# A change to a kernel

A Trainium2 kernel in raw Bass. Each change is traced through the code before it is run; then its result is given, and at the end why.

## The inputs

From the reference program:

~~~python
D_MODEL = 1024
BATCH = 1
SEQ = 512
DEPTH = 1
MEM_LEN = 256
ROPE_THETA = 10000.0
EPS = 1e-6
Q_BLOCK = 128
DSA_HEADS = 8
DSA_HEAD_DIM = 64
IDX_HEADS = 8
IDX_DIM = 64
TOPK_MAX = 256
MLA_HEADS = 8
MLA_NOPE = 64
MLA_ROPE = 32
MLA_QK = MLA_NOPE + MLA_ROPE
MLA_V = 64
MLA_Q_RANK = 256
MLA_KV_RANK = 128
MEM_HEADS = 4
MEM_HEAD_DIM = 64
N_GROUPS = 4
EXPERTS_PER_GROUP = 4
N_EXPERTS = N_GROUPS * EXPERTS_PER_GROUP
TOPK_IN_GROUP = 2
D_EXPERT = 256
DSA_WIDTH = DSA_HEADS * DSA_HEAD_DIM
MLA_WIDTH = MLA_HEADS * MLA_V
IN_SIZES = (DSA_WIDTH, DSA_HEAD_DIM, DSA_HEAD_DIM, IDX_HEADS * IDX_DIM, IDX_DIM, IDX_HEADS,
            MLA_Q_RANK, MLA_KV_RANK, MLA_ROPE, D_MODEL, D_MODEL)
IN_OFFSETS = tuple(int(v) for v in np.cumsum(IN_SIZES)[:-1])
N_IN = int(sum(IN_SIZES))
DEPTH_2 = 2
HEAD_DIM = 64
ROPE_DIM = HEAD_DIM // 4
ROPE_THETA_2 = 500000.0
FOX_HEADS = D_MODEL // (2 * HEAD_DIM)
NSA_HEADS = D_MODEL // (2 * HEAD_DIM)
NSA_KV_GROUPS = 2
CMP_BLOCK = 32
def setup_inputs(seed=0):
    out = dict(first_inputs(seed))
    for name, value in second_inputs(seed + 1).items():
        if name != "x":
            out[name + "_2"] = value
    return out
def setup_inputs(seed=0):
    import zlib
    import numpy as np
    out = dict(_drawn_inputs(seed))
    spreads = {}
    factors = {'dsa_q_norm_g': 8.0,
     'dsa_k_norm_g': 5.503,
     'mla_cq_norm_g': 7.129,
     'mla_ckv_norm_g': 7.236,
     'mla_q_norm_g': 8.0,
     'mla_k_norm_g': 7.876,
     'mem_x_norm_g': 5.473,
     'mem_q_norm_g': 7.843,
     'mem_k_norm_g': 8.0,
     'ev_cmp_pos_k_2': 200.0,
     'ev_cmp_pos_v_2': 78.064,
     'od_lambda_2': 8.0,
     'od_subln_g_2': 200.0,
     'moe_norm_g': 7.529,
     'moe_expert_bias': 8.0,
     'sandwich_g_2': 3.141,
     'mem_norm_g_2': 20.501}
    for name, (base, spread) in spreads.items():
        noise = np.random.default_rng([zlib.crc32(name.encode()), seed]).standard_normal(out[name].shape)
        drawn = base * np.exp(spread * noise) if base else spread * noise
        out[name] = __import__('jax').numpy.asarray(drawn.astype(out[name].dtype))
    for name, factor in factors.items():
        out[name] = (out[name] * factor).astype(out[name].dtype)
    return out
~~~

## The kernel

This version passes the check below. Parts that the changes do not touch are left out, as marked.

~~~python
import math
from collections import deque
from contextlib import ExitStack
import numpy as np
import concourse.bass as bass
import concourse.mybir as mybir
from concourse.alu_op_type import AluOpType as ALU
F32 = mybir.dt.float32
F32R = mybir.dt.float32r
I32 = mybir.dt.int32
ACT = mybir.ActivationFunctionType
AX = mybir.AxisListType.X
T = 512
NQ = 4
D = 1024
DC = 8
EPS = 1e-6
NEG = -1e30
LOWEST = -3e38
LAM_INIT = 0.8 - 0.6 * math.exp(-0.3)
# ... lines 21 to 27 stand in the diff
NTA = 4
NTD = 2
NBANK = 7
AMID = 2
NSA = 3
NSD = 4
A_Q, A_K, A_V, A_IQ, A_IK, A_IW, A_CQ, A_CKV, A_KPE, A_GD, A_GM = (
    0, 512, 576, 640, 1152, 1216, 1224, 1480, 1608, 1640, 2664)
(E_FQ, E_FK, E_FV, E_FL, E_NQ, E_KC, E_VC, E_KS, E_VS, E_KW, E_VW, E_GL) = (
    0, 512, 1024, 1536, 1544, 2056, 2184, 2312, 2440, 2568, 2696, 2824)
def cols(a, b):
    return tuple(range(a, b))
SPREAD = (*range(8), *range(16, 40), *range(8, 16), *range(40, 64))
def spread_cols(a, b):
    return tuple(h + k for h in range(a, b, 64) for k in SPREAD)
def chunked(v):
    return np.ascontiguousarray(v.reshape(-1, 128).T)
def column(*parts):
    out = np.zeros((128, 1), np.float32)
    at = 0
    for p in parts:
        if isinstance(p, int):
            at += p
            continue
        out[at:at + len(p), 0] = p
        at += len(p)
    return out
SMALL = [
    ("g_attn", 8, lambda a: chunked(a["attn_norm_g"][0])),
    ("g_q", 1, lambda a: column(a["dsa_q_norm_g"][0], a["dsa_q_norm_g"][0])),
    ("g_k", 1, lambda a: column(a["dsa_k_norm_g"][0], a["dsa_k_norm_g"][0])),
    ("g_cq", 2, lambda a: chunked(a["mla_cq_norm_g"][0])),
    ("g_ckv", 1, lambda a: chunked(a["mla_ckv_norm_g"][0])),
    ("g_mqn", 1, lambda a: column(*[a["mla_q_norm_g"][0][0:64]] * 2)),
    ("g_mqr", 1, lambda a: column(*[a["mla_q_norm_g"][0][64:96]] * 4)),
    ("g_mkn", 1, lambda a: column(*[a["mla_k_norm_g"][0][0:64]] * 2)),
    ("g_mk", 1, lambda a: column(a["mla_k_norm_g"][0])),
    ("g_memx", 8, lambda a: chunked(a["mem_x_norm_g"][0])),
    ("g_mem", 8, lambda a: chunked(a["mem_norm_g"][0])),
    ("g_memq", 1, lambda a: column(a["mem_q_norm_g"][0], a["mem_q_norm_g"][0])),
    ("g_memk", 1, lambda a: column(a["mem_k_norm_g"][0], a["mem_k_norm_g"][0])),
    ("g_moe", 8, lambda a: chunked(a["moe_norm_g"][0])),
    ("w_router", 160, lambda a: np.concatenate([a["moe_w_group"][0], a["moe_w_expert"][0]], axis=1)
        .reshape(8, 128, 20).transpose(1, 0, 2).reshape(128, 160)),
    ("e_bias", 16, lambda a: np.broadcast_to(a["moe_expert_bias"][0], (128, 16))),
    ("sand", 96, lambda a: np.concatenate([chunked(a["sandwich_g_2"][l, j]) for l in range(2) for j in range(6)], axis=1)),
    ("g_mem2", 16, lambda a: np.concatenate([chunked(a["mem_norm_g_2"][l]) for l in range(2)], axis=1)),
    ("f_bias", 1, lambda a: column(*[a["ev_fox_fbias_2"][0]] * 2, 48, *[a["ev_fox_fbias_2"][0]] * 2)),
    ("pos_k", 32, lambda a: np.concatenate([a["ev_cmp_pos_k_2"][0].T[SPREAD, :]] * 2, axis=0)),
    ("pos_v", 32, lambda a: np.concatenate([a["ev_cmp_pos_v_2"][0].T] * 2, axis=0)),
    ("w2_k", 64, lambda a: a["ev_cmp_w2_k_2"][0][:, SPREAD]),
    ("w2_v", 64, lambda a: a["ev_cmp_w2_v_2"][0]),
    ("lambda", 256, lambda a: np.broadcast_to(a["od_lambda_2"][0].reshape(256), (128, 256))),
    ("g_sub", 1, lambda a: chunked(a["od_subln_g_2"][0])),
]
SMALL_AT = {}
NSMALL = 0
for _name, _n, _ in SMALL:
    SMALL_AT[_name] = (NSMALL, _n)
    NSMALL += _n
def rotation(n, heads, half):
    m = np.zeros((128, 128), np.float32)
    for h0 in range(0, n, heads):
        for i in range(half):
            m[h0 + half + i, h0 + i] = -1.0
            m[h0 + i, h0 + half + i] = 1.0
    return m
def shape_constants():
    ident = np.eye(128, dtype=np.float32)
    blk = np.zeros((128, 128), np.float32)
    blk[:64, :64] = 1.0
    blk[64:, 64:] = 1.0
    blk4 = np.zeros((128, 4), np.float32)
    blk4[np.arange(128), np.arange(128) // 32] = 1.0
    tri = np.zeros((128, 512), np.float32)
    k = np.arange(128)
    tri[:, 384:] = np.where(k[None, :] <= k[:, None], 0.0, NEG)
    q = np.arange(T).reshape(NQ, 128)
    cmp_end = np.arange(NCMP) * 16 + 31
    cm = np.where(cmp_end[None, None, :] <= q.T[:, :, None], 0.0, NEG).astype(np.float32)
# ... lines 108 to 143 left out
class Plan:
# ... lines 145 to 154 left out
    def tables(self):
# ... lines 156 to 160 left out
        self.at_raw, self.raw_before = rotation_of([RAW_X if r else RAW for r in self.routed])
        halves = [m for m in range(self.n_tiles) if self.split[m]]
        slots, before = rotation_of([HALVES_X if self.routed[m] else HALVES for m in halves])
        self.half = dict(zip(halves, slots))
        self.before = {m: None if b is None else halves[b] for m, b in zip(halves, before)}
# ... lines 166 to 172 left out
    def reachable(self, n, m):
        half, raw = self.before.get(n), self.raw_before[n]
        if self.routed[n] and m < self.first_routed:
            return False
        return (half is None or half < m) and (raw is None or self.split[raw] or raw < m)
def rotation_of(sizes):
    users, slots, before = {}, [], []
# ... lines 180 to 182 left out
        before.append(users.get(i))
        users[i] = n
    return slots, before
class Side:
    def __init__(self, name, plan, e, pools=()):
        self.name, self.plan, self.e = name, plan, e
        self.count, self.seen, self.last = {}, {}, None
        self.pools = {p: deque((i, ()) for i in range(n)) for p, n in pools}
        self.next_split, self.next_block, self.steps = 0, 0, 0
        self.beside = iter(())
    def done(self, *key):
        if not key:
            self.steps += 1
            key = ("step", self.name, self.steps)
        name = f"{SAME.get(key[0], key[0])}_{self.name}"
        self.count[name] = self.count.get(name, 0) + 1
        self.plan.at[key] = (name, self.count[name])
        self.last = key
        return self.plan.sem(name), 1
    def landing(self, name, *key):
        self.count[name] = self.count.get(name, 0) + 16
        self.plan.at[key] = (name, self.count[name])
        self.last = key
        return self.plan.sem(name), 16
    def alias(self, *key):
        if self.last in self.plan.at:
            self.plan.at[key] = self.plan.at[self.last]
    def wait_ge(self, *key):
        key = key or self.last
        if key not in self.plan.at:
            assert self.plan.dry, key
            return
        name, value = self.plan.at[key]
        if value > self.seen.get(name, 0):
            self.seen[name] = value
            self.e.wait_ge(self.plan.sem(name), value)
    def take(self, pool, *key):
        i, after = self.pools[pool].popleft()
        for k in after:
            self.wait_ge(*k)
        self.plan.slot[key] = i
        return i
    def give(self, pool, key, *after):
        self.pools[pool].append((self.plan.slot[key], after))
    def give_next(self, pool, key, *after):
        self.pools[pool].appendleft((self.plan.slot[key], after))
    def set_apart(self, pool, other, n):
        self.pools[other] = deque(self.pools[pool].popleft() for _ in range(n))
    def put_back(self, pool, other):
        self.pools[pool].extend(self.pools.pop(other))
    def tick(self, n=1):
        for _ in range(n):
            next(self.beside, None)
    def flush(self):
        for _ in self.beside:
            pass
def bc(ap, n):
    return ap.unsqueeze(2).broadcast_to([ap.shape[0], ap.shape[1], n])
def by_tile(ap, n):
    return ap.rearrange("p (i m) -> p i m", i=n)
class Kernel:
    def __init__(self, nc, ctx, dram):
        self.nc, self.dram = nc, dram
        self.plan = Plan(nc, ctx)
        def sb(name, shape, dt=F32):
            return ctx.enter_context(nc.sbuf_tensor(name, shape, dt))
        self.xT = sb("xT", [128, DC, T])
        with ExitStack() as own:
            self.hh = own.enter_context(nc.sbuf_tensor("hh", [128, DC, T], F32R))
        self.S_h = sb("S_h", [128, DC, T])
        with ExitStack() as own:
            self.hl = own.enter_context(nc.sbuf_tensor("hl", [128, DC, T], F32R))
        self.S_l = sb("S_l", [128, DC, T])
        self.raw = sb("raw", [128, RAW, 1024])
        self.wh = sb("wh", [128, HALVES, 1024], F32R)
        self.wl = sb("wl", [128, HALVES, 1024], F32R)
        with ExitStack() as own:
            self.act = own.enter_context(nc.sbuf_tensor("act", [128, 32, T], F32R))
            self.Y = own.enter_context(nc.sbuf_tensor("Y", [128, DC, T], F32))
            self.wr = own.enter_context(nc.sbuf_tensor("wr", [128, 2, 160], F32R))
# ... lines 263 to 269 stand in the diff
            self.rows = ob("rows", [128, NQ * ROW])
            self.Xb = ob("Xb", [128, 2, ROW])
            self.aT = ob("aT", [128, 2, 2, 2, 128], F32R)
            self.acts = ob("acts", [128, 2, 256])
            self.below = ob("below", [128, 128])
            self.identr = ob("identr", [128, 128], F32R)
        self.area = sb("area", [128, 24, T])
        self.S = sb("Sb", [128, 2, NQ, T])
        self.PT = sb("PT", [128, NQ, T])
        self.PTf = self.PT[:, :, :].rearrange("p a b -> p (a b)")
        self.O = sb("O", [128, NQ, T])
        self.sel = sb("sel", [128, 3, T])
        self.tab = sb("tab", [128, 4, T])
        self.ta = sb("ta", [128, NTA, T])
        self.td = sb("td", [128, NTD, T])
        self.small = sb("small", [128, NSMALL])
        self.const = sb("const", [128, NCONST])
        self.R = sb("R", [128, T])
        self.rt = sb("rt", [128, NQ])
        self.et = sb("et", [128, NQ])
        self.stat = sb("stat", [128, NSA + NSD, 32])
        self.mis = sb("mis", [128, 512])
        self.banks = [ctx.enter_context(nc.psum_tensor(f"ps{i}", [128, T], F32))[:, :] for i in range(8)]
        self.ACC = self.banks[NBANK]
        self.ident, self.ones, self.blk = self.cs("ident"), self.cs("ones"), self.cs("blk")
        self.eps = self.cs("eps")
    def sm(self, name, j=0, n=1, rows=slice(0, 128)):
        a = SMALL_AT[name][0] + j
        return self.small[rows, a:a + n]
    def cs(self, name, j=0, n=None, rows=slice(0, 128)):
        a, w = CONST_AT[name]
# ... lines 301 to 306 stand in the diff
        return (self.wh[:, i, :], self.wl[:, i, :]) if i < HALVES else (self.wh_x[:, i - HALVES, :],
                                                                       self.wl_x[:, i - HALVES, :])
    def bank(self, *key):
        return self.banks[self.plan.slot.get(key, 0)]
    def tan(self, *key):
        return self.ta[:, self.plan.slot.get(key, 0), :]
    def tdn(self, *key):
        return self.td[:, self.plan.slot.get(key, 0), :]
    def st_a(self, *key):
        return self.stat[:, self.plan.slot.get(key, 0), :]
    def st_d(self, *key):
        return self.stat[:, NSA + self.plan.slot.get(key, 0), :]
    def h(self, st):
        return [(self.hh[:, k, :], self.hl[:, k, :], [("hi", st, k), ("lo", st, k)]) for k in range(DC)]
    def parts(self, hi, lo, n, *key):
        return [(self.act[:, hi + c, :], self.act[:, lo + c, :], [("hi", *key, c), ("lo", *key, c)]) for c in range(n)]
    def tri(self, i):
        return self.cs("tri", 384 - 128 * i, 128 * (i + 1))
def weights_sp(K, me):
    plan, at, group = K.plan, 0, {}
# ... lines 327 to 333 stand in the diff
            me.wait_ge("wl", b)
        else:
            me.wait_ge("wused", b)
        if plan.routed[m]:
            g, n = plan.routed[m]
            if g >= 4 and g not in group and not plan.dry:
                me.wait_ge("route", "groups")
                group[g] = me.e.value_load(K.group_of[0:1, g - 4:g - 3], min_val=0, max_val=3)
            src = K.dram["d_moe"][g % 4, n, :, :]
            if g in group:
                src = K.dram["d_moe"][bass.ds(group[g], 1), n:n + 1, :, :].rearrange("a b p c -> (a b p) c")
# ... lines 345 to 351 stand in the diff
        split_to(K, me, K.plan.reach[K.plan.tile[key] if key else 0])
def split_to(K, me, last):
    plan = K.plan
    while me.next_split <= last:
        m = me.next_split
        me.next_split += 1
        if not plan.split[m]:
            continue
        raw, (hi, lo) = K.raw_tile(m), K.halves(m)
        if me.name == "act":
            me.wait_ge("raw", m)
            free_half(K, me, m)
            me.e.activation(hi, raw, ACT.Copy).then_inc(*me.done("wh", m))
        elif me.name == ("pool" if (m % 2 or m in plan.low_pool) and not plan.routed[m] else "dve"):
            me.wait_ge("raw", m)
            free_half(K, me, m)
            me.wait_ge("wh", m)
            me.e.tensor_tensor(lo, raw, hi.bitcast(F32), ALU.subtract).then_inc(*me.done("wl", m))
def free_half(K, me, m):
    if K.plan.before[m] is not None:
        me.wait_ge("wused", K.plan.before[m])
    elif K.plan.half[m] >= HALVES:
        me.wait_ge("end", "pe", ("matt", "mem0"))
def block(K, me, split, key):
    plan = K.plan
    if plan.dry:
        while plan.blocks and len(plan.blocks) % 8 and plan.blocks[-1][0] != split:
            plan.blocks.append((plan.blocks[-1][0], None))
        plan.blocks.append((split, key))
        return len(plan.blocks) - 1
    while plan.blocks[me.next_block] != (split, key):
        me.next_block += 1
    me.next_block += 1
    return me.next_block - 1
def padded(K, b):
    end = b + 1
    while end % 8 and end < len(K.plan.blocks) and K.plan.blocks[end][1] is None:
        end += 1
    return end % 8 == 0 or end == len(K.plan.blocks)
def raw_of(K, tile):
    return K.raw[:, 0, :] if K.plan.dry else K.raw_tile(tile)
def halves_of_tile(K, tile):
    return (K.wh[:, 0, :], K.wl[:, 0, :]) if K.plan.dry else K.halves(tile)
def keep_warm(K, me, key, bank):
    for _ in range(K.warm.get(key, 0)):
        me.e.matmul(bank[:, 0:128], K.ones, K.ones, start=True, stop=True)
def linear(K, me, key, name, layer, columns, src, m=128, n=T, row0=0, after=None, pool="ps", amid=None):
    bank = K.banks[me.take(pool, *key)]
    keep_warm(K, me, key, bank)
    for k, (hi, lo, ready) in enumerate(src):
        b = block(K, me, lo is not None, (name, layer, row0 + 128 * k, columns))
        tile, c = b // 8, slice(b % 8 * 128, b % 8 * 128 + m)
        last, end = k == len(src) - 1, padded(K, b) and not K.plan.dry
        for r in ready:
            me.wait_ge(*r)
        if lo is None:
            me.wait_ge("raw", tile)
            mm = me.e.matmul(bank[0:m, 0:n], raw_of(K, tile)[:, c], hi, start=k == 0, stop=last)
        else:
            me.wait_ge("wh", tile)
            me.wait_ge("wl", tile)
            wh, wl = halves_of_tile(K, tile)
            me.e.matmul(bank[0:m, 0:n], wh[:, c], hi, start=k == 0, stop=False)
            me.e.matmul(bank[0:m, 0:n], wh[:, c], lo, start=False, stop=False)
            mm = me.e.matmul(bank[0:m, 0:n], wl[:, c], hi, start=False, stop=last)
        if end:
            mm.then_inc(*me.done("wused", tile))
        if amid and k == AMID:
            norm_spread_pe(K, me, amid)
        if last:
            K.plan.tile[key] = tile
            if end:
                me.alias(*key)
            else:
                mm.then_inc(*me.done("mm", *key))
                me.alias(*key)
    if after is not None:
        me.give(pool, key, *after)
    return bank
def linear_group(K, me, specs, src, norm=None):
# ... lines 432 to 434 left out
    for k, (hi, lo, ready) in enumerate(src):
# ... lines 436 to 454 left out
        for bank, (b, end), (key, name, layer, columns, m) in zip(banks, blocks, specs):
# ... lines 456 to 460 left out
            elif last:
# ... lines 462 to 465 left out
def column_sums(K, me, acc, sq, key, first, last, rows=128, ncol=T, nh=1):
# ... lines 467 to 476 left out
def spread_root(K, me, key, s, inv, after, rows=128, ncol=T, nh=1):
# ... lines 478 to 490 left out
LAST_ADDED = {"n0": 3, "n1": 6, "n2": 6, "n3": 6, "n5": 5, "n6": 6, "n8": 5, ("y", "x4"): 6, ("y", "x7"): 6,
              ("y", ("ffn", 0)): 5, ("y", ("ffn", 1)): 5, ("y", "x5"): 5, ("y", "x8"): 5, "n4": 3, "n7": 3}
def summed_tiles(st):
# ... lines 494 to 497 left out
    return [7, 0] if st in ("n3", "n6") else [0, 7]
def tile_sum(st, k):
    return ("ss", st) if k == summed_tiles(st)[-1] else ("ssk", st, k)
def squares_act(K, me, st, k, src, *ready):
# ... lines 502 to 507 left out
    elif k:
# ... lines 509 to 520 left out
    order = summed_tiles(st)
# ... lines 522 to 534 left out
def root_act(K, me, st, acc, summed, width, ncol=T, nh=1):
# ... lines 536 to 538 left out
    me.e.activation(s, summed_columns(acc, ncol, nh), ACT.Sqrt, bias=K.eps, scale=1.0 / width).then_inc(*me.done("root", st))
    me.give("sa", ("stat", st), ("bc", st))
def root_dve(K, me, st, ncol=T, nh=1):
# ... lines 542 to 544 left out
def chunk_act(K, me, st, k, *ready):
# ... lines 546 to 548 left out
    if st != "n0":
        me.wait_ge("hfree", st)
# ... lines 551 to 621 left out
def heads_pe(K, me, st, weight, src, items, norm, group, done=False, values=None):
# ... lines 623 to 639 left out
    if own_norm:
# ... lines 641 to 644 left out
        elif not values:
# ... lines 646 to 665 left out
def heads_act(K, me, st, items, norm, group, done=False, lag=2):
# ... lines 667 to 692 left out
def scaled_var_dve(K, me, st, acc, norm, width, nh=1):
# ... lines 694 to 704 left out
def scaled_root_act(K, me, st, nh=1, late=None):
# ... lines 706 to 729 left out
def heads_dve(K, me, st, items, norm, group, done=False, lag=2, hold=0):
# ... lines 731 to 734 left out
    for step in range(n_ + 3):
# ... lines 736 to 739 left out
        if 0 <= n < n_:
# ... lines 741 to 755 left out
            elif it["norm"]:
# ... lines 757 to 771 left out
def heads_pool(K, me, st, items, lag=2):
# ... lines 773 to 780 left out
def values_turn_pe(K, me, st, items, n, ntile, pool="ps"):
# ... lines 782 to 788 left out
def values_pe(K, me, st, items, ntile=NQ, ticks=0):
# ... lines 790 to 806 left out
def values_act(K, me, st, items, ntile=NQ, ticks=0):
# ... lines 808 to 815 left out
def values_out_dve(K, me, st, items, n, ntile, norm=None):
    m = items[n]["m"]
    dst, src = items[n]["dst"], by_tile(K.bank("turn", st, n)[:, 0:m * ntile], ntile)
# ... lines 819 to 831 left out
def values_dve(K, me, st, items, ntile=NQ, ticks=0, norm=None):
# ... lines 833 to 840 left out
def values_pool(K, me, st, items, ticks=0):
# ... lines 842 to 896 left out
def turned_at(K, a, it, p, h, pk):
# ... lines 898 to 900 left out
    elif h == 0:
        at = (0, 512, 896)[pk]
    elif pk == 0:
# ... lines 904 to 972 left out
def attention_pool(K, me, a, items, ticks=0):
# ... lines 974 to 1057 left out
def attention_pe(K, me, a, items, ticks=0):
# ... lines 1059 to 1073 left out
def attention_act(K, me, a, items, first=(), pt_first=(), ticks=0, finish=None):
# ... lines 1075 to 1090 left out
def attention_dve(K, me, a, items, first=(), pt_first=(), ticks=0, values=None, finish=None):
# ... lines 1092 to 1123 left out
def whole_at(K, it):
    return (K.S_l if it["add"] else K.O)[:, it["c"], :]
# ... lines 1126 to 1136 left out
    K.o_last[c] = key
# ... lines 1138 to 1143 left out
def whole_out(K, me, st, at, ready, war):
    for c in range(4):
        if me.name == ("pool" if c % 2 else "dve"):
# ... lines 1147 to 1149 left out
            me.e.tensor_copy(K.area[:, at + c, :], K.O[:, c, :]).then_inc(*me.done("whole", st, c))
def halves_of(K, me, st, c, hi, lo, src, ready, war, eng):
# ... lines 1152 to 1156 left out
    elif me.name == eng:
# ... lines 1158 to 1166 left out
def angle_table(K, me, tb, j, pos, scratch, free, war=()):
# ... lines 1168 to 1236 left out
def head_sums(K, me, acc, sq, key, column, ones, first=False, last=False, rows=slice(0, 128)):
# ... lines 1238 to 1249 left out
def latent_pe(K, me):
    for c in range(4):
        linear(K, me, ("L", "kn", c), "mla_w_ukv", 0, K.c_kn[c], K.src_kv, 128, after=[("raw", "kn", c)])
# ... lines 1253 to 1289 left out
def square_of(K, me, key, src, summed, rows=slice(0, 128)):
# ... lines 1291 to 1293 left out
def heads_root_act(K, me, st, scale=1.0):
# ... lines 1295 to 1297 left out
def latent_act(K, me):
    me.wait_ge("tok", "idx", 0)
    square_of(K, me, ("kpe",), K.common, ("ss", "kpe"), COMMON)
    for c in range(4):
        me.wait_ge("L", "kn", c)
        square_of(K, me, ("kn", c), K.bank("L", "kn", c), ("ss", "kn", c))
        for g in range(2):
            rows = slice(64 * g, 64 * g + 64)
            me.e.activation(K.k_head[2 * c + g][0:64, :], K.bank("L", "kn", c)[rows, :], ACT.Copy,
                            scale=K.sm("g_mkn", rows=rows)).then_inc(*me.done("raw", "kn", c))
# ... lines 1308 to 1330 left out
def keys_dve(K, me, n):
    me.wait_ge("bc", "mlak", n)
    me.wait_ge("raw", "kn", n // 2)
# ... lines 1334 to 1399 left out
def mixer_tables(K):
    a, O = K.area, K.O
    K.early_gates = (2, 3, 5, 6, 8, 9, 11, 12, 14, 15)
    K.g_idx, K.g_lat, K.g_mla, K.g_ka, K.g_dsa = (2, 3), 5, (None, 6, None, 8, None, 9, None, 11), 12, (14, None, 15)
    K.gate_dve = (14, 15)
# ... lines 1405 to 1408 left out
    K.gate_home = {2: a[:, 16, :], 3: a[:, 17, :], 5: a[:, 18, :], 14: a[:, 0, :], 15: a[:, 1, :]}
    K.gate_war = {2: [], 3: [], 5: [], 14: [("end", "pe", "mla_att")], 15: [("end", "pe", "mla_att")]}
    K.i_idx = [item(cols(A_IW, A_IW + 8) + (None,) * 56 + cols(A_KPE, A_KPE + 32), a[0:96, 19, :], 96, m=96),
               item(cols(A_IK, A_IK + 64) * 2, a[:, 4, :], rope=0)]
    K.i_idx += [item(cols(A_IQ + 128 * c, A_IQ + 128 * c + 128), a[:, c, :], rope=0) for c in range(4)]
    late = K.mis[:, 160:192]
    K.i_qa = [item(cols(A_Q + 128 * c, A_Q + 128 * c + 128), a[:, 20 + c, :], norm=(2, 64, K.sm("g_q")), rope=0,
                   late=(late[:, 8 * c:8 * c + 8], 64 ** -0.5)) for c in range(4)]
# ... lines 1417 to 1421 left out
    K.late_mla, K.src_q, K.src_kv = late, src_q, src_kv
    K.q_head, K.k_head = ([a[:, n + h, :] for h in range(8)] for n in (0, 8))
    K.common = a[COMMON, 19, :]
    K.qr = [K.S[:, 0, 2 + r, :] for r in range(2)]
    K.c_kn = [cols(256 * c, 256 * c + 64) + cols(256 * c + 128, 256 * c + 192) for c in range(4)]
    K.c_qn = [cols(192 * c, 192 * c + 64) + cols(192 * c + 96, 192 * c + 160) for c in range(4)]
    K.c_qr = [sum((cols(96 * (4 * r + h) + 64, 96 * (4 * r + h) + 96) for h in ORDER), ()) for r in range(2)]
    vb = a[:, 16:20, :]
    K.i_vb = [dict(weight="mla_w_ukv", cols=cols(256 * c + 64, 256 * c + 128) + cols(256 * c + 192, 256 * c + 256),
                   src=src_kv, m=128, dst=vb[:, :, 128 * c:128 * c + 128],
                   war=[("kr", 7)] + [("spilled", m) for m in (2, 3, 5)]) for c in range(4)]
    K.i_mla_att = [causal(K.q_head[n][0:96, :], K.k_head[n][0:96, :], 96 ** -0.5, lambda j, n=n: vb[:, j, 64 * n:64 * n + 64],
                          [("qn", n // 2), ("tok", "mlar", 1 + n // 4), ("keys", n)], [("val", "vb", n // 2)], n // 2, K.tri,
                          war=[("end", "pe", "vb")], late=late[:, 8 * (n // 2):8 * (n // 2) + 8],
                          late_tok=[("late", "mlaq")]) for n in range(8)]
    war = [("end", "pe", "mla_att")]
    K.i_ka = [item(cols(A_K, A_K + 64) * 2, a[:, 4, :], norm=(2, 64, K.sm("g_k")), rope=0, war=war)]
    dv = a[:, 5, 0:256].rearrange("p (i m) -> p i m", i=NQ)
    K.i_dv = [dict(weight="w_in", cols=cols(A_V, A_V + 64), src=K.h("n0"), m=64, dst=dv, war=war)]
    def dsa_mask(i):
        return K.tri(0) if i == 0 else K.sel[:, i - 1, 0:128 * (i + 1)]
    K.i_dsa = []
    for n in range(8):
        rows = slice(64 * (n % 2), 64 * (n % 2) + 64)
        K.i_dsa.append(causal(a[rows, 20 + n // 2, :], a[rows, 4, :], 64 ** -0.5, lambda j: dv[:, j, :],
                              [("tok", "qa", n // 2), ("tok", "ka", 0)], [("val", "dv", 0)], n // 2, dsa_mask,
                              late=late_qa[:, 8 * (n // 2):8 * (n // 2) + 8], late_tok=[("late", ("qa", n // 2))],
                              mask_tok=[("mask", i) for i in range(1, NQ)], war=[("whole", "ob", c) for c in range(4)]))
# ... lines 1450 to 1478 left out
def gate_spilled_act(K, me, m):
    src = K.gate_home[m] if m in K.gate_home else K.tan("kept", m)
# ... lines 1481 to 1484 left out
    me.e.dma_start(K.dram["d_gate"][m, :, :], src).then_inc(*me.landing(f"spill{e % 3}", "spilled", m))
def gate_back(K, m):
    n, g = divmod(m, 2)
    return K.S[:, n // 4, n % 4, :] if g else K.area[:, 16 + n, :]
def gate_back_act(K, me, m):
# ... lines 1490 to 1496 left out
    me.e.dma_start(gate_back(K, m), K.dram["d_gate"][m, :, :]).then_inc(*me.landing(f"spill{e % 3}", "gate_back", m))
# ... lines 1498 to 1503 left out
def mixer_pe(K, me):
# ... lines 1505 to 1511 left out
    for i in range(NQ):
        tp = me.e.transpose(bank[:, 8 * i:8 * i + 8], K.area[0:8, 19, 128 * i:128 * i + 128], K.ident[0:8, 0:8])
    tp.then_inc(*me.done("iwt"))
    me.give("ps", ("iw",), ("iw",))
    for i in range(1, NQ):
        w = 128 * (i + 1)
        for n in range(8):
# ... lines 1519 to 1522 left out
            me.e.matmul(bank[:, 0:w], K.area[rows, n // 2, 128 * i:128 * i + 128], K.area[rows, 4, 0:w], start=True,
# ... lines 1524 to 1543 left out
    me.beside = gates_pe(K, me, K.g_mla)
# ... lines 1545 to 1547 left out
    me.beside = gates_pe(K, me, K.g_dsa)
    attention_pe(K, me, "dsa", K.i_dsa, ticks=1)
    oa, ob = K.parts(0, 4, 4, "oa"), K.parts(8, 12, 4, "ob")
    for m in range(2 * DC):
# ... lines 1552 to 1554 left out
        linear(K, me, ("branch", m), ("w_branch_dsa", "w_branch_mla")[g], 0, cols(128 * n, 128 * n + 128), (oa, ob)[g],
               after=[("gated", m)])
    me.alias("end", "pe", "gates")
    me.alias("hfree", "n1")
# ... lines 1559 to 1579 left out
def mixer_act(K, me):
    me.e.dma_start(K.const[:, 0:129], K.dram["d_const"][:, 0:129]).then_inc(*me.landing("const0", "const0"))
# ... lines 1582 to 1626 left out
    me.beside = gates_att_act(K, me, K.g_mla)
# ... lines 1628 to 1633 left out
    me.beside = gates_att_act(K, me, K.g_dsa)
# ... lines 1635 to 1637 left out
    parts_of(K, me, "ob", 4, 8, lambda c: K.area[:, 16 + c, :], [("whole", "ob", c) for c in range(4)],
             [("end", "pe", "dsa")])
    me.beside = angle_table(K, me, 4, 2, None, later_scratch(K), (), [("end", "pe", "dsa")])
# ... lines 1641 to 1663 left out
def mixer_dve(K, me):
# ... lines 1665 to 1694 left out
    me.beside = select_dve(K, me)
# ... lines 1696 to 1713 left out
    whole_out(K, me, "ob", 16, [("out", "mla_att", c) for c in range(4)], [("end", "pe", "mla_att")])
# ... lines 1715 to 1718 left out
    me.beside = gates_att_dve(K, me, K.g_dsa)
# ... lines 1720 to 1722 left out
    parts_of(K, me, "ob", 4, 8, lambda c: K.area[:, 16 + c, :], [("whole", "ob", c) for c in range(4)],
             [("end", "pe", "dsa")])
    free = [("end", "pe", "dsa")] + [(h, "oa", c) for h in ("hi", "lo") for c in (1, 2)]
    me.beside = angle_table(K, me, 4, 2, K.O[:, 0, :].bitcast(I32), later_scratch(K), free)
# ... lines 1727 to 1754 left out
def mixer_pool(K, me):
# ... lines 1756 to 1766 left out
    me.e.dma_start(K.dram["d_ys"][last:last + 128, :], zeros[:, 0:D]).then_inc(*me.landing("zeros", "zeros", "last"))
    for b in range(NBLK):
        me.e.dma_start(K.dram["d_xs"][128 * b:128 * b + 128, :], zeros).then_inc(*me.landing("zeros", "zeros", b))
# ... lines 1770 to 1775 left out
    me.beside = gates_ahead(K, me, K.g_mla)
    attention_pool(K, me, "mla_att", K.i_mla_att, ticks=1)
    whole_out(K, me, "ob", 16, [("out", "mla_att", c) for c in range(4)], [("end", "pe", "mla_att")])
# ... lines 1779 to 1781 left out
    me.beside = gates_ahead(K, me, K.g_dsa)
# ... lines 1783 to 1785 left out
    parts_of(K, me, "ob", 4, 8, lambda c: K.area[:, 16 + c, :], [("whole", "ob", c) for c in range(4)],
# ... lines 1787 to 1789 left out
    me.e.dma_start(K.O[:, 0, :].bitcast(I32), K.dram["d_pos"][:, 1, :]).then_inc(*me.landing("pos2", "pos", 4))
# ... lines 1791 to 1809 left out
def residual_pe(K, me, v, name, layer, src, norm=None, side=None):
# ... lines 1811 to 1823 left out
def residual_act(K, me, v, norm, side=None):
# ... lines 1825 to 1838 left out
def residual_dve(K, me, v, before, norm, side=None):
# ... lines 1840 to 1858 left out
def residual_pool(K, me, v, norm, side=None):
# ... lines 1860 to 1870 left out
def sandwich_pe(K, me, v, name, layer, src, side=None):
# ... lines 1872 to 1881 left out
def sandwich_act(K, me, v, norm, side=None):
# ... lines 1883 to 1892 left out
def sandwich_dve(K, me, v, gain_j, before, norm, war=(), side=None):
# ... lines 1894 to 1905 left out
def sandwich_pool(K, me, v, before, norm, side=None):
# ... lines 1907 to 1982 left out
def mem_tables(K):
# ... lines 1984 to 1994 left out
    def mT(s):
        base = K.mem[s]["base"]
        return K.area[:, base:base + 4, :].rearrange("p a (b t) -> p (a b) t", b=2)
# ... lines 1998 to 2011 left out
def mem_load(K, me, s):
    for k in K.mem[s]["war"]:
        me.wait_ge(*k)
    me.e.dma_start(K.mT(s), K.dram[K.mem[s]["dram"]][:, :, :]).then_inc(*me.landing("memory", "memory", s))
# ... lines 2016 to 2102 left out
def memory_tables(K, s, norm):
    m, at = K.mem[s], K.mem[s]["at"]
    late = [K.mis[:, 192 + 8 * c:200 + 8 * c] for c in range(2)]
    q = [item(cols(128 * c, 128 * c + 128), K.area[:, at + c, :]) for c in range(2)]
# ... lines 2107 to 2111 left out
    for n in range(4):
        rows = slice(64 * (n % 2), 64 * (n % 2) + 64)
        def mats(i, n=n, rows=rows):
            return [(K.area[rows, at + n // 2, 128 * i:128 * i + 128], K.kT[rows, n // 2, :])]
# ... lines 2116 to 2123 left out
def memory_pe(K, me, s, norm, after):
# ... lines 2125 to 2127 left out
    me.alias("hfree", after)
# ... lines 2129 to 2380 left out
def moe_pe(K, me):
# ... lines 2382 to 2388 left out
    me.alias("hfree", "n3")
# ... lines 2390 to 2498 left out
def moe_act(K, me):
# ... lines 2500 to 2507 left out
    def load_block(b):
# ... lines 2509 to 2512 left out
        me.e.dma_start(K.Xb[:, b % 2, :], K.dram["d_xs"][128 * b:128 * b + 128, :]).then_inc(
            *me.landing(f"block{b % 2}", "block", b))
# ... lines 2515 to 2521 left out
    def store(b):
# ... lines 2523 to 2526 left out
        me.e.dma_start(K.dram["d_ys"][128 * b:128 * b + 128, :], K.y_rows[b % 2]).then_inc(
            *me.landing(f"stored{b % 2}", "stored", b))
# ... lines 2529 to 2562 left out
    for k in range(DC):
        chunk_act(K, me, "n3", k, ("x", "x3", k))
# ... lines 2565 to 2583 left out
def moe_dve(K, me):
# ... lines 2585 to 2633 left out
    for k in range(DC + 1):
# ... lines 2635 to 2638 left out
        if k:
            chunk_dve(K, me, "n3", k - 1)
def moe_pool(K, me):
# ... lines 2642 to 2644 left out
    for i in range(NQ):
        for half in range(2):
            me.wait_ge("row", i, half)
        me.e.indirect_dma_start(K.dram["d_xs"][:, :], bass.IndirectOffsetOnAxis(ap=K.dest[:, i:i + 1], axis=0), K.row[i],
                                None).then_inc(*me.landing("sorted", "sorted", i))
# ... lines 2650 to 2652 left out
    for i in range(NQ):
        me.e.indirect_dma_start(K.y_rows[i], None, K.dram["d_ys"][:, :],
                                bass.IndirectOffsetOnAxis(ap=K.dest[:, i:i + 1], axis=0)).then_inc(
            *me.landing(f"returned{i}", "returned", i))
    ahead(K, me, ("moe", NBLK - 1, 22))
    group_ahead(K, me, "x3", 0)
    for k in range(DC):
        squares_pool(K, me, "n3", k)
# ... lines 2661 to 2735 left out
def ffn_pe(K, me, l, norm):
    parts, st = ffn_units(l), ("ffn", l)
    for n in range(4):
        if n < 3:
            gated_pe(K, me, st, n, parts[n], K.h(norm), norm)
        if n == 2:
            me.alias("hfree", K.next_norm[st])
# ... lines 2743 to 2801 left out
def even_tables(K):
    a = K.area
# ... lines 2804 to 2810 left out
    K.i_fv = [dict(weight="ev_w_in_2", cols=cols(E_FV + 128 * c, E_FV + 128 * c + 128), src=K.h("n3"), m=128,
# ... lines 2812 to 2831 left out
    K.i_vsw = [dict(weight="ev_w_in_2", cols=cols(o, o + 128), src=K.h("n3"), m=128, dst=d, war=war)
# ... lines 2833 to 2843 left out
def forget_gates(K, me):
    if me.name == "dve":
        me.wait_ge("tok", "fqk", 0)
        me.wait_ge("end", "pe", "moe")
        me.e.tensor_scalar(K.z, K.area[:, 12, :], K.sm("f_bias"), None, ALU.add).then_inc(*me.done("forget", "fz"))
# ... lines 2849 to 2867 left out
    if me.name == "act":
        me.wait_ge("forget", "cr")
        me.e.activation(K.az[32:56, :], K.area[32:56, 12, :], ACT.Sigmoid).then_inc(*me.done("forget", "bgate"))
# ... lines 2871 to 2881 left out
def block_half(K, s, half):
    a0 = 10 + 4 * s + 2 * half
    return K.area[:, a0:a0 + 2, :].rearrange("p a b -> p (a b)")[:, 0:2 * NCMP * 16]
def compressed_side(K, me):
    e, a = me.e, K.area
# ... lines 2887 to 2900 left out
    for s in range(2):
        hs = a[0:2 * NCMP, 18, 256 * s:256 * s + 128]
        u = a[0:2 * NCMP, 18, 256 * s + 128:256 * s + 256]
        for l0 in range(0, 32, 8):
            if me.name == "pe":
# ... lines 2906 to 2908 left out
                for l in range(l0, l0 + 8):
                    b = block(K, me, False, ("cmp_w1", s, l, None))
                    tile, end = b // 8, padded(K, b) and not K.plan.dry
                    me.wait_ge("raw", tile)
# ... lines 2913 to 2917 left out
                    elif l == 31:
# ... lines 2919 to 2924 left out
            elif me.name != "sp":
# ... lines 2926 to 3071 left out
def even_pe(K, me):
    h = K.h("n3")
    heads_pe(K, me, "fqk", "ev_w_in_2", h, K.i_fqk, "n3", 3)
# ... lines 3075 to 3078 left out
    heads_pe(K, me, "nsa", "ev_w_in_2", h, K.i_nsa, "n3", 0)
# ... lines 3080 to 3082 left out
    me.alias("hfree", "n4")
# ... lines 3084 to 3086 left out
def even_act(K, me):
    heads_act(K, me, "fqk", K.i_fqk, "n3", 3)
# ... lines 3089 to 3093 left out
    heads_act(K, me, "nsa", K.i_nsa, "n3", 0)
# ... lines 3095 to 3102 left out
def even_forget_out(K, me):
    last = len(pairs_of(K.i_branch)) - 1
    parts_of(K, me, "of", 4, 0, lambda c: K.area[:, 20 + c, :], [("whole", "of", c) for c in range(4)],
# ... lines 3106 to 3109 left out
def even_dve(K, me):
    heads_dve(K, me, "fqk", K.i_fqk, "n3", 3)
    me.beside = forget_gates(K, me)
    values_dve(K, me, "fv", K.i_fv, ticks=1, norm="n3")
# ... lines 3114 to 3117 left out
    heads_dve(K, me, "nsa", K.i_nsa, "n3", 0)
    values_dve(K, me, "vsw", K.i_vsw, norm="n3")
# ... lines 3120 to 3128 left out
def even_pool(K, me):
    heads_pool(K, me, "fqk", K.i_fqk)
    values_pool(K, me, "fv", K.i_fv)
    for p in range(4):
# ... lines 3133 to 3138 left out
        me.e.tensor_scalar(K.area[:, 15 + p % 2, :], K.CR, K.cs("pick", p, 1), None, ALU.mult).then_inc(
# ... lines 3140 to 3160 left out
def diff_tables(K):
    a = K.area
# ... lines 3163 to 3284 left out
def diff_pe(K, me):
# ... lines 3286 to 3306 left out
    me.alias("hfree", "n7")
# ... lines 3308 to 3436 left out
def tables(K):
    oa = [(h, "oa", c) for h in ("hi", "lo") for c in range(4)]
    K.mg_war = [("end", "pe", "dsa")] + [(h, "ob", c) for h in ("hi", "lo") for c in range(4)]
# ... lines 3440 to 3455 left out
    order = ["n0", "n1", "n2", "n3", ("y", "x4"), "n4", ("y", "x5"), "n5", ("y", ("ffn", 0)), "n6", ("y", "x7"), "n7",
             ("y", "x8"), "n8", ("y", ("ffn", 1))]
    gains = dict(n0=("g_attn", 0), n1=("g_memx", 0), n2=("g_moe", 0), n3=("sand", 0), n4=("sand", 16), n5=("sand", 32),
# ... lines 3459 to 3463 left out
    K.second = {"mla_att": None, "dsa": [K.area[:, 6 + n, :] for n in range(8)], "nsa": [K.S_h[:, n, :] for n in range(8)],
                "fox": [K.area[:, 17 + n, :] for n in range(7)] + [K.sel[:, 2, :]]}
# ... lines 3466 to 3530 left out
def sp_program(K, me):
    d = K.dram
    weights = weights_sp(K, me)
    me.e.dma_start(K.small[:, :], d["d_small"][:, :]).then_inc(*me.landing("small", "small"))
    for k in range(DC):
        me.e.dma_start(K.xT[:, k, :], d["d_x"][:, k, :]).then_inc(*me.landing(f"x{k}", "x", 0, k))
        if k in FIRST_AT:
            next(weights, None)
    me.e.dma_start(K.const[:, 129:NCONST], d["d_const"][:, 129:NCONST]).then_inc(*me.landing("const", "const"))
    me.e.dma_start(K.O[:, 0, :].bitcast(I32), d["d_pos"][:, 0, :]).then_inc(*me.landing("pos", "pos", 0))
# ... lines 3541 to 3543 left out
    for n in range(DC):
        me.wait_ge("x", ("ffn", 1), n)
        me.e.dma_start(d["d_out"][:, n, :], K.xT[:, n, :]).then_inc(*me.landing("out", "stored", n))
# ... lines 3547 to 3636 left out
~~~

## The check

Each version is built for the chip and then run in the instruction-level simulator with its race detector on. The run must end, and the outputs must be finite and agree with the reference within bounds. A version can fail by a data race, a semaphore race, a deadlock, NaN or inf, wrong values, a read of memory that it has not written, or a refusal by the build. The simulator fills memory that was never written with NaN and refuses most reads of bytes that still belong to an earlier tile.

## Change 1, to the kernel above

~~~diff
--- before.py
+++ after.py
@@ -21,7 +21,8 @@
 NCMP = 31
 RAW = 4
 HALVES = 3
-RAW_X = 8
+RAW_O = 8
+RAW_X = 16
 HALVES_X = 5
 NBLK = 7
 ROW = D + 4
@@ -263,7 +264,7 @@
         with ExitStack() as own:
             def ob(name, shape, dt=F32):
                 return own.enter_context(nc.sbuf_tensor(name, shape, dt))
-            self.raw_x = ob("raw_x", [128, RAW_X - RAW, 1024])
+            self.raw_x = ob("raw_x", [128, RAW_O - RAW, 1024])
             self.wh_x = ob("wh_x", [128, HALVES_X - HALVES, 1024], F32R)
             self.wl_x = ob("wl_x", [128, HALVES_X - HALVES, 1024], F32R)
             self.XT = ob("XT", [128, 2, 2, DC, 128], F32R)
@@ -301,6 +302,9 @@
         return self.const[rows, a + j:a + j + (w - j if n is None else n)]
     def raw_tile(self, m):
         i = self.plan.at_raw[m]
+        if i >= RAW_O:
+            half, j = (self.S_h, self.S_l)[(i - RAW_O) // 4], 2 * ((i - RAW_O) % 4)
+            return half[:, j:j + 2, :].rearrange("p a b -> p (a b)")
         return self.raw[:, i, :] if i < RAW else self.raw_x[:, i - RAW, :]
     def halves(self, m):
         i = self.plan.half.get(m, 0)
@@ -327,7 +331,9 @@
     for m in range(plan.n_tiles):
         b = plan.raw_before[m]
         if b is None:
-            if plan.at_raw[m] >= RAW:
+            if plan.at_raw[m] >= RAW_O:
+                me.wait_ge("hfree", "n3")
+            elif plan.at_raw[m] >= RAW:
                 me.wait_ge("end", "pe", ("matt", "mem0"))
         elif plan.split[b]:
             me.wait_ge("wh", b)
@@ -345,7 +351,8 @@
         else:
             src = K.dram["d_w"][at, :, :]
             at += 1
-        me.e.dma_start(K.raw_tile(m), src).then_inc(*me.landing(f"raw{plan.at_raw[m]}", "raw", m))
+        i = plan.at_raw[m]
+        me.e.dma_start(K.raw_tile(m), src).then_inc(*me.landing(f"raw{i}" if i < RAW_O else f"x{i - RAW_O}", "raw", m))
         yield
 def ahead(K, me, key=None):
     if key in K.plan.tile or key is None:
~~~

### Trace

1. Hunks in diff order.
- Constants: `RAW_O = 8` is new and `RAW_X` goes from 8 to 16. This feeds `rotation_of` in `Plan.tables`, for routed tiles only.
- `raw_x` keeps its shape, [128, 4, 1024], now written as `RAW_O - RAW`.
- `raw_tile`: slots 8 to 15 map to pairs of rows of `S_h` and `S_l`.
- `weights_sp`, first use: slots 8 to 15 wait for ("hfree", "n3"); slots 4 to 7 keep the "mem0" wait.
- `weights_sp`, semaphore: slots 8 to 15 use the names `x0` to `x7`; slots 0 to 7 keep `raw{i}`.

2. Space and shape. `raw_x` has 8 - 4 = 4 tiles, as before, so no SBUF is added. Slot 8 gives (8-8)//4 = 0 and j = 0, so `S_h[:, 0:2, :]`. Slot 11 gives j = 6, rows 6:8. Slot 12 gives `S_l`, j = 0. Slot 15 gives `S_l[:, 6:8, :]`. Each view is [128, 2, 512] rearranged to a contiguous [128, 1024], the shape of a raw tile. The eight views are disjoint and in bounds. F32 matches the source tile and the operands of `activation` and `tensor_tensor`. The partition comes from dim 0 with a contiguous last dim, which is legal for a DMA issued from SP.

3. Do other accessors of raw tiles know the new slots? `split_to` and `raw_of` both go through `raw_tile`. `halves` is indexed by `HALVES`, not by `RAW_X`. Unrouted tiles still rotate over `RAW` = 4 slots, so nothing later in the program names slot 8 or above.

4. What lives in those bytes? `hh` is allocated in an `ExitStack` that closes before `S_h` is made, so `S_h` lies over `hh`, and `S_l` over `hl` likewise. During the moe these bytes hold the halves of the normalised input "n2". A raw DMA into them must come after the last read of h("n2"). The wait is `me.wait_ge("hfree", "n3")`, and `moe_pe` sets it by `me.alias("hfree", "n3")`, taking the value of the last engine-attached increment on the tensor engine. MATMULs complete in program order, so that increment covers earlier matmul reads.

5. Could another engine read `hh` or `hl` after that alias? The old writer, `chunk_act(K, me, "n3", k, ("x", "x3", k))`, also waited for x3, which would hide a late reader; the new DMA has only hfree. The printed uses of `K.h(...)` are tensor-engine operands guarded by ("hi", ...) and ("lo", ...). The low halves come before the tensor engine's reads through those waits. `identr`, in F32R, fits rows being turned by the tensor engine from both halves. The lines of `moe_pe` before the alias are left out, as are the homes of `K.row` and `K.y_rows`, so this rests on the meaning of the key.

6. Earlier users of `S_h` and `S_l` as scratch are `whole_at` (`S_l`) and `K.second["nsa"]` (`S_h`). The "nsa" use is in the later layer, after n3. Any `S_l` use in the mixer or memory attention precedes the writing of h("n2") into the same bytes, and hfree n3 follows that.

7. Reuse inside the ring. A later tile on slot 8 has `raw_before` = b, with `plan.split[b]` true for routed tiles split into halves. SP then waits for ("wh", b) and ("wl", b). The scalar engine reads raw to write wh; the vector engine reads raw to write wl. Both reads are finished. This branch is unchanged and does not depend on the slot's address.

8. The exit: the n3 chunks write `hh` and `hl` again. Is hfree n3 alone enough, since it now fires before the raw DMAs? It is not, but `chunk_act` here also takes ("x", "x3", k). x3 needs `y_rows` gathered from `d_ys`; the gather needs the stored blocks, and those need the expert matmuls. The matmuls wait for ("wh", tile) and ("wl", tile), so every raw DMA and every split read of a routed tile has completed. `chunk_dve(K, me, "n3", k - 1)` follows the x3 work in its own loop. The chain closes for the last block, b = 6, too, but by way of `last_row` and the tensor engine, not by a stored block.

9. Semaphores. `x{k}` was raised to 16 by the initial load on the SP side. The new landing runs on the same `Side`, so `self.count` continues: the first tile in slot 8 gets ("x0", 32), the next 48. Can a wait for 16 be met by a raw DMA? The initial x tile was consumed for n0, and hfree n3 descends from that work, so the first increment is complete before the second DMA is issued. For the third, SP has waited wh of the previous tile, whose writer waited for the full 32. One DMA is in flight per semaphore, as the Trainium skill's DMA page asks. The names from `done` carry an engine suffix, such as `x_dve`, and do not collide.

10. Loader order. SP issues tiles in stream order and now stops at the first tile of slot 8 until hfree n3. Does the tensor engine need a later tile before that alias? The next tiles in the stream are expert tiles, and the alias stands near the start of `moe_pe`, ahead of the expert matmuls. Dynamic groups (`g >= 4`) wait for the route separately, much later in the stream.

11. Can a splitter block on such a tile too early? If `rotation_of` prefers unused slots, the routed tiles take 4, 5, 6, 7, 8. Five half slots let reach at the first routed tile extend to first_routed + 4, the tile of slot 8. A scalar or vector engine that calls `ahead` for the first moe tile before its work for h("n2") or the row copies would wait for raw while SP waits for hfree, a cycle. `if self.routed[n] and m < self.first_routed: return False` stops every call made with an earlier key. Calls with a moe key before the rows are in left-out lines, and so is the body of `rotation_of`. The printed call, ("moe", NBLK - 1, 22) on the pool side, comes after routing and splits no routed tile. This cycle stays possible but not shown.

12. `reachable` for unrouted tiles after the moe: `raw_before` may name other routed tiles than before, but `self.split[raw]` is true for them, so the answer does not depend on which.

13. Weighing. Shapes, aliasing, ring reuse, semaphore counts and the return of `hh` to n3 all close. The riskiest new access is the DMA into `S_h[:, 0:2, :]` over h("n2"), closed by `me.wait_ge("hfree", "n3")`. What remains is an early `ahead` forming a cycle, then an unseen reader or scratch user of `S_h` or `S_l` inside the moe. Neither is shown by a printed line, so the forecast is a pass, with deadlock as the leading alternative.

Verdict before the run: it passes the check (chance of passing: 68 in 100).

### Result

The version passed the check. It also gave the right result on a Trainium2 chip.

## Why change 1 passed

A near version failed with a data race:

~~~text
RaceCondition: Single-core race (core 0)
WRITE(area) without proper synchronization with prior op WRITE(raw_x) that updates s_raw4 to 16, but this WRITE only waited on s_raw4 >= 0. Both are SDMA packets (numbered per (queue, engine) ring, over the whole run, in the order their producers registered them): prior is packets on HWDGE queue of SP (qSPDynamicHW) engines 0,1,2,3,4,5,6,7,8,9,10,11,12,13,14,15 (#69 on engine 0); current is packets on HWDGE queue of SP (qSPDynamicHW) engines 0,1,2,3,4,5,6,7,8,9,10,11,12,13,14,15 (#73 on engine 0): same ring (engine 0), but no packet from #69 up to (not including) #73 carries DMB or WB, and a b [cut]
[cut]
~~~

From that version to this one:

~~~diff
--- before.py
+++ after.py
@@ -304,5 +304,6 @@
         i = self.plan.at_raw[m]
         if i >= RAW_O:
-            return self.area[:, 2 * (i - RAW_O):2 * (i - RAW_O) + 2, :].rearrange("p a b -> p (a b)")
+            half, j = (self.S_h, self.S_l)[(i - RAW_O) // 4], 2 * ((i - RAW_O) % 4)
+            return half[:, j:j + 2, :].rearrange("p a b -> p (a b)")
         return self.raw[:, i, :] if i < RAW else self.raw_x[:, i - RAW, :]
     def halves(self, m):
@@ -331,5 +332,7 @@
         b = plan.raw_before[m]
         if b is None:
-            if plan.at_raw[m] >= RAW:
+            if plan.at_raw[m] >= RAW_O:
+                me.wait_ge("hfree", "n3")
+            elif plan.at_raw[m] >= RAW:
                 me.wait_ge("end", "pe", ("matt", "mem0"))
         elif plan.split[b]:
~~~

Slots 8 to 15 are new homes for weight DMAs, so they must share no bytes with a raw slot still in use, and their old contents must be dead. `half, j = (self.S_h, self.S_l)[(i - RAW_O) // 4], 2 * ((i - RAW_O) % 4)` meets the first need. `S_h` and `S_l` are allocated before `raw`, and only `hh` and `hl` are overlaid by them. `me.wait_ge("hfree", "n3")` meets the second, because those bytes hold the split input of the moe until the tensor engine has read it.

The near version put the slots in `self.area`. `raw_x` is opened in an `ExitStack` that closes just before `area` is allocated, so `area` can reuse its bytes. The message confirms the overlap: WRITE(area) met WRITE(raw_x), which raised s_raw4 to 16, with s_raw4 only waited to 0. The pair is likely slot 8 in `area[:, 0:2, :]` over slot 4. The near version's first-use branch waited only for "mem0", which says nothing of a tile loaded since. Both DMAs run on the SP queue, and the DMA skill page says that a shared ring does not order their writes. The rule comes from that page and the message; the overlap comes from the code and the message.

The trace in hindsight. The forecast was right. Step 4 decided it: `S_h` and `S_l` lie over `hh` and `hl`, and hfree n3 orders the DMA after the reads. Step 2 showed the eight views disjoint from each other but never tested them against `raw_x`, wh_x or the other tensors under `area`, which is the overlap that broke the near version. Steps 5, 6, 8, 10 and 11 rested partly on left-out lines: the moe readers before the alias, the `add` users of `S_l`, the path to x3, the place of the alias, and `rotation_of`. Steps 7 and 12 assumed that routed tiles are split. The result settles, for this build and its simulator run, the deadlock doubt of step 11 and the unseen-reader doubt of step 5.

To carry over. When a DMA ring gains slots in borrowed SBUF, check from the allocation order that the new slots share no bytes with the ring's own old slots, and that the first-use wait covers the last reader of the borrowed bytes; issue on the same queue does not order the writes.
